# A change to a kernel

A Trainium2 kernel in raw Bass. Each change is traced through the code before it is run; then its result is given, and at the end why.

## The inputs

From the reference program:

~~~python
D_MODEL = 1024
BATCH = 1
SEQ = 128
DEPTH = 2
DEC_BATCH = 1
DEC_SEQ = 512
PAST_LEN = 128
GRID_W = 64
RET_HEADS = 4
RET_DK = 128
RET_DV = 256
RET_QK_W = RET_HEADS * RET_DK
RET_V_W = RET_HEADS * RET_DV
RET_CHUNK = 128
NA_HEADS = 8
NA_DH = 64
NA_W = NA_HEADS * NA_DH
NA_WIN_H = 8
NA_WIN_W = 16
Q_BLOCK = 128
D_FF = -(-8 * D_MODEL // (3 * 256)) * 256
ROPE_BASE = 10000.0
EPS = 1e-6
IN_WIDTHS = (RET_QK_W, RET_QK_W, RET_V_W, RET_V_W, NA_W, NA_W, NA_W)
IN_WIDTH = sum(IN_WIDTHS)
kernel_name = 'hybrid_retention_natten_diffusion_step'
_drawn_inputs = setup_inputs
def setup_inputs(seed: int = 0) -> dict:
    key = jax.random.key(seed)
    ks = jax.random.split(key, 24)
    f32 = jnp.float32
    nrm = lambda k, shape, s: jax.random.normal(k, shape, f32) * s
    gamma0 = 1.0 - 2.0 ** (-5.0 - np.arange(RET_HEADS, dtype=np.float32))
    logit0 = jnp.asarray(np.log(gamma0 / (1.0 - gamma0)), f32)
    return {
        'x_prompt': nrm(ks[0], (BATCH, SEQ, D_MODEL), 1.0),
        'x_sample': nrm(ks[1], (DEC_BATCH, DEC_SEQ, D_MODEL), 1.0),
        'cache_na_k': nrm(ks[2], (DEC_BATCH, DEPTH, PAST_LEN, NA_HEADS, NA_DH), 1.0),
        'cache_na_v': nrm(ks[3], (DEC_BATCH, DEPTH, PAST_LEN, NA_HEADS, NA_DH), 1.0),
        'state_ret': nrm(ks[4], (DEC_BATCH, DEPTH, 2, RET_HEADS, RET_DK, RET_DV), 0.5),
        'c': nrm(ks[5], (DEC_BATCH, D_MODEL), 1.0),
        'c_ctx': nrm(ks[6], (D_MODEL,), 1.0),
        'w_ada': nrm(ks[7], (DEPTH, D_MODEL, 6 * D_MODEL), 0.5 * D_MODEL ** -0.5),
        'b_ada': nrm(ks[8], (DEPTH, 6 * D_MODEL), 0.01),
        'norm_pre_mix': 1.0 + nrm(ks[9], (DEPTH, D_MODEL), 0.05),
        'norm_post_mix': 1.0 + nrm(ks[10], (DEPTH, D_MODEL), 0.05),
        'norm_pre_ffn': 1.0 + nrm(ks[11], (DEPTH, D_MODEL), 0.05),
        'norm_post_ffn': 1.0 + nrm(ks[12], (DEPTH, D_MODEL), 0.05),
        'w_in': nrm(ks[13], (DEPTH, D_MODEL, IN_WIDTH), D_MODEL ** -0.5),
        'ret_decay_logit': logit0[None, None, :] + nrm(ks[14], (DEPTH, 2, RET_HEADS), 0.1),
        'ret_gn_gain': 1.0 + nrm(ks[15], (DEPTH, RET_V_W), 0.05),
        'na_rpb': nrm(ks[16], (DEPTH, NA_HEADS, 2 * NA_WIN_H - 1, 2 * NA_WIN_W - 1), 0.02),
        'w_ret_out': nrm(ks[17], (DEPTH, RET_V_W, D_MODEL), RET_V_W ** -0.5),
        'w_na_out': nrm(ks[18], (DEPTH, NA_W, D_MODEL), NA_W ** -0.5),
        'w_gate': nrm(ks[19], (DEPTH, D_MODEL, 2 * D_MODEL), D_MODEL ** -0.5),
        'w_o': nrm(ks[20], (DEPTH, D_MODEL, D_MODEL), D_MODEL ** -0.5),
        'w_ffn_gate': nrm(ks[21], (DEPTH, D_MODEL, D_FF), D_MODEL ** -0.5),
        'w_ffn_up': nrm(ks[22], (DEPTH, D_MODEL, D_FF), D_MODEL ** -0.5),
        'w_ffn_down': nrm(ks[23], (DEPTH, D_FF, D_MODEL), D_FF ** -0.5),
    }
def setup_inputs(seed=0):
    import zlib
    import numpy as np
    out = dict(_drawn_inputs(seed))
    spreads = {}
    factors = {'norm_post_ffn': 2.787, 'na_rpb': 45.981}
    for name, (base, spread) in spreads.items():
        noise = np.random.default_rng([zlib.crc32(name.encode()), seed]).standard_normal(out[name].shape)
        drawn = base * np.exp(spread * noise) if base else spread * noise
        out[name] = __import__('jax').numpy.asarray(drawn.astype(out[name].dtype))
    for name, factor in factors.items():
        out[name] = (out[name] * factor).astype(out[name].dtype)
    return out
~~~

## The kernel

This version passes the check below. Parts that the changes do not touch are left out, as marked.

~~~python
from contextlib import ExitStack
import numpy as np
import concourse.bass as bass
from concourse import mybir
P = 128
D = 1024
KD = D // P
NS, NP_ = 512, 128
T = NS + NP_
HALF = T // 2
DEPTH = 2
RH, DV = 4, 256
NPAIR = 4
GW, GR = 64, 8
WIN = 16
DFF = 2816
FB = DFF // 256
ADA = 6 * KD
SLAB = 1024
RING, MORE = 4, 4
AHEAD = 3
TILES = T // P
CUT = 3 * P
PER_LAYER = 138
SLABS = DEPTH * PER_LAYER
NARROW, WIDE, W_O, LAST = 46, 56, 64, 130
ADA_RING = 4
EPS = 1e-6
K_SCALE = P ** -0.5
Q_SCALE = 64 ** -0.5
BIG = 1e30
# ... lines 32 to 34 left out
ACT = mybir.ActivationFunctionType
ALU = mybir.AluOpType
N_PRE_MIX, N_POST_MIX, N_PRE_FFN, N_POST_FFN, GN, B_ADA = (KD * i for i in range(6))
NPAR = 11 * KD
SH1, SC1, G1, SH2, SC2, G2 = (KD * i for i in range(6))
ADA_ORDER = [a + c for c in range(KD) for a in (SC1, SH1)] + [a + c for a in (G1, SC2, SH2, G2) for c in range(KD)]
BLOCKS = [(0, 2, 0), (0, 3, 1), (1, 3, 1), (2, 2, 2)]
KIND_W = [256, 384, 256]
KIND_AT = [0, 384, 896]
STRIP_AT = [128, 0, 0]
BIASW = 1280
PLACE = [{0: 1, 1: 2, "ctx": 0}, {0: 1, 1: 2, 2: 3, "ctx": 0}, {2: 1, 3: 2, 1: 3, "ctx": 0}, {2: 1, 3: 2, "ctx": 0}]
STEPS = NPAIR * 5
DIAG, CTX_DIAG = 384, 896
ORDER = (4, 0, 1, 2, 3)
RELW = 2 * NS
class Tally:
    def __init__(self, step=1):
        self.step, self.count = step, 0
    def add(self, n=1):
        self.count += n * self.step
    def value(self, more=0):
        return self.count + more * self.step
class Units(Tally):
    def __init__(self, eng, tiles, ready, free):
        super().__init__()
        self.eng, self.tiles, self.ready, self.free = eng, tiles, ready, free
    def tile(self, back=0):
        return self.tiles[(self.count - back) % 2]
    def take(self):
        self.eng.wait_ge(self.free[self.count % 2], self.count // 2)
        return self.tile()
    def give(self, instruction):
        instruction.then_inc(self.ready, 1)
        self.add()
    def get(self):
        self.eng.wait_ge(self.ready, self.count + 1)
        return self.tile()
    def release(self, instruction):
        instruction.then_inc(self.free[self.count % 2], 1)
        self.add()
    def wait_released(self, back):
        self.eng.wait_ge(self.free[(self.count - back) % 2], (self.count - back) // 2 + 1)
def build(nc, x_in, w_main, w_first, w_ada, params, decay, state_in, ctx_k, ctx_v, biases, ccol, cvec,
# ... lines 79 to 81 left out
    with ctx:
        arena0 = -(-nc.sbuf_base // 32) * 32
        room = nc.sbuf_usable_end - arena0
        nc.alloc_sbuf_tensor("arena", [P, (room - 64) // 4], F32)
        top = [0]
        def at(name, shape, offset, dt=F32):
            return nc.alloc_sbuf_tensor_at(name, shape, dt, offset=arena0 + offset)
        def fixed(name, shape, dt=F32):
            n = int(np.prod(shape[1:])) * (2 if dt == F16 else 4)
            t = at(name, shape, top[0], dt)
            top[0] += -(-n // 32) * 32
            return t
        def sem(name):
            return ctx.enter_context(nc.semaphore(name))
# ... lines 96 to 108 left out
        NL = DEPTH * 2 * RH
        lg = fixed("lg", [P, NL])
        nlg = fixed("nlg", [P, NL])
        lt = fixed("lt", [P, 6, NL])
        zh = fixed("zh", [P, 2])
        mod = fixed("mod", [P, DEPTH, 6 * KD, 2])
# ... lines 115 to 126 left out
        Z = top[0]
        class Map:
            def __init__(self, start):
                self.p = Z + start
            def __call__(self, name, shape, dt=F32):
                n = int(np.prod(shape[1:])) * (2 if dt == F16 else 4)
                t = at(name, shape, self.p, dt)
                self.p += -(-n // 32) * 32
                assert self.p <= room, (name, self.p, room)
                return t
        B = KD * T * 4
# ... lines 138 to 168 left out
        HI, LO = (0, 3), (1, 2)
# ... lines 170 to 201 left out
        xu = u0("xu", [P, TILES, D])
        xt = at("xt", [P, KD, T], Z)
        wf = [at(f"first{k}", [P, 2 * D], k * 2 * D * 4) if k < 5 else u0(f"first{k}", [P, 2 * D]) for k in range(KD)]
        mrows = u0("mrows", [P, 512])
# ... lines 206 to 222 left out
        unit = [ctx.enter_context(nc.psum_tensor(f"unit{i}", [P, 2, 512], F32)) for i in range(2)]
        sc = [ctx.enter_context(nc.psum_tensor(f"sc{i}", [P, 512], F32)) for i in range(2)]
        tp = [ctx.enter_context(nc.psum_tensor(f"tp{i}", [P, 512], F32)) for i in range(2)]
        def sems(names):
            return [sem(n) for n in names.split()]
        w_in, w_hi, w_lo = ([sem(f"{n}{i}") for i in range(RING + MORE)] for n in ("w_in", "w_hi", "w_lo"))
        first_in = [sem(f"first_in{k}") for k in range(KD)]
        cc_ready, sums_ready, rows_1, rows_2, turned = sems("cc_ready sums_ready rows_1 rows_2 turned")
        early_in, csb_in, zv_ready = sems("early_in csb_in zv_ready")
        ada_more = [sem(f"ada_more{i}") for i in range(ADA_RING)]
        unit_ready = sem("unit_ready")
        unit_free = [sem(f"unit_free{i}") for i in range(2)]
        unit_hi, const_in, cv_load, const_set, ada_done, cs_ready, mod_ready = sems("unit_hi const_in cv_load const_set ada_done cs_ready mod_ready")
        ss_ready, rt_ready, rr_ready, xn_ready, xs_ready = sems("ss_ready rt_ready rr_ready xn_ready xs_ready")
        tr_ready, tr_free, hmh_ready, hm_ready, z_ready, zh_ready, hm0_ready = sems("tr_ready tr_free hmh_ready hm_ready z_ready zh_ready hm0_ready")
        wo_done, gm_ready, rows_out, gains_in = sems("wo_done gm_ready rows_out gains_in")
        yv_ready, ysd_ready, yn_scaled, x_saved, x_back = sems("yv_ready ysd_ready yn_scaled x_saved x_back")
        lg_e, lg_z, dst_ready, dexp_ready, swap_ready, roped, qk_hi, qk_ready = sems("lg_e lg_z dst_ready dexp_ready swap_ready roped qk_hi qk_ready")
        qd_full, qd_hi, qd_ready, s0_in, s0_hi, s0_ready = sems("qd_full qd_hi qd_ready s0_in s0_hi s0_ready")
        sc_ready, p_full, p_hi, p_ready, kt_ready, kz_hi, kz_ready = sems("sc_ready p_full p_hi p_ready kt_ready kz_hi kz_ready")
# ... lines 243 to 254 left out
        def f32(ap):
            return ap.bitcast(F32)
        def halves(ap):
            return ap.rearrange("p (a b) -> p a b", a=2)
        def flat(ap):
            return ap.rearrange("p a b -> p (a b)")
        def heads_of(ap, pairs=2):
            return ap.rearrange("p (t q h n) -> p t q h n", q=pairs, h=2, n=64)
        def whole(u, to, special):
            if special:
                return [(u[:, 0, 0:CUT], to[:, 0:CUT]), (u[:, 1, 0:T - CUT], to[:, CUT:T])]
            return [(u[:, :, 0:HALF], halves(to))]
        STREAMS = ((0, slice(0, NS)), (1, slice(NS, T)))
        BIAS_AT = [slice(KIND_AT[n], KIND_AT[n] + KIND_W[n] + P) for n in range(3)]
        EARLY, CONSTS = 16 * 4, 16 * 3
        def width(v):
            return (BLOCKS[v % 5][1] + 1) * P if v % 5 < 4 else P
        def pieces(p, j):
            return min(32, -(-(j + 1) * 33 // 5)) if p < NPAIR - 1 else min(32, -(-(j + 1) * 32 // 7))
        LIN_AT = [[1, 2, 3, 4]] * (NPAIR - 1) + [[1, 3, 5, 6]]
        def halves_at(i):
            return [(p, h) for p in range(NPAIR) for h in range(4) if p * 5 + LIN_AT[p][h] == i]
        AV_AT = [slice(256, 512), slice(0, 256), slice(256, 384)]
        def weighed_at(i):
            return [(p, group) for p in range(NPAIR) for group in range(3) if p * 5 + (3, 5, 6)[group] == i]
        def sums_at(i):
            return [(p, half) for p in range(NPAIR) for half in range(2) if p * 5 + (4, 7)[half] == i]
        SPLIT_AT = (3, 6, 8, 11, 13, 16, 20)
        AV_HALF = [(slice(256, 512), slice(0, 256)), (slice(0, 384), slice(256, T))]
        slot, turn_of, prior = [], [], []
        last, uses = [-1] * (RING + MORE), [0] * (RING + MORE)
        for i in range(SLABS):
            j = i % PER_LAYER
            may = range(2) if NARROW <= j < WIDE else range(RING) if j < WIDE or LAST <= j < LAST + 4 else range(RING, RING + MORE) if j >= LAST - 2 else range(RING + MORE)
            s_ = min(may, key=lambda n: (last[n], n < RING))
            uses[s_] += 1
            slot.append(s_); turn_of.append(uses[s_]); prior.append(last[s_])
            last[s_] = i
        def banks(i):
            return tp if i % 2 else sc
        def by_two(i):
            return i >= TILES and (i // TILES != 2 or i % TILES >= 2)
        def halves_of(i):
            return sum(by_two(n) for n in range(i + 1))
        slab_done = []
        @block.tensor
        def _(pe):
            U = Units(pe, unit, unit_ready, unit_free)
            slabs, heads, lins, downs, tiles = (Tally() for _ in range(5))
            def product(out, a, b, first, last):
                pe.matmul(out, a[0], b[0], start=first, stop=False)
                pe.matmul(out, a[0], b[1], start=False, stop=False)
                return pe.matmul(out, a[1], b[0], start=False, stop=last)
            def linear(w, acts, chunks, wait_chunk=None):
                u = U.take()
                for k in range(chunks):
                    if wait_chunk:
                        wait_chunk(k)
                    a, n, f, z = w(k), HALF, k == 0, k == chunks - 1
                    xs = [[t[:, k, h * n:(h + 1) * n] for t in acts] for h in range(2)]
                    for h in range(2):
                        pe.matmul(u[:, h, 0:n], a[0], xs[h][0], start=f, stop=False)
                        pe.matmul(u[:, h, 0:n], a[0], xs[h][1], start=False, stop=False)
                    for h in range(2):
                        mm = pe.matmul(u[:, h, 0:n], a[1], xs[h][0], start=False, stop=z)
                U.give(mm)
            def slab(cols):
                i = slabs.count
                pe.wait_ge(w_lo[slot[i]], turn_of[i])
                slabs.add()
                hi, lo = (t[slot[i]][:, :].rearrange("p (k n) -> p k n", n=cols) for t in (wh, wl))
                return lambda k, c=0: (hi[:, k, c:c + P], lo[:, k, c:c + P]), hi, lo
            def slab_over(n=1):
                slab_done.extend([(unit_ready, U.count)] * n)
            def column(wait_chunk=None):
                w, _, _ = slab(P)
                linear(w, (hmh, hml), KD, wait_chunk)
                slab_over()
            def values():
                parts = [slab(256)[1:] for _ in range(2)]
                for tiles in (range(4), range(4, 5)):
                    u = U.take()
                    for t in tiles:
                        out = u[:, t % 4 // 2, t % 2 * 256:t % 2 * 256 + 256]
                        for k in range(KD):
                            a = [m[:, k, t * P:(t + 1) * P] for m in (hmh, hml)]
                            hi, lo = parts[k // 4]
                            mm = product(out, a, (hi[:, k % 4, :], lo[:, k % 4, :]), k == 0, k == KD - 1)
                    U.give(mm)
                slab_over(2)
            def turn_tile():
                i = tiles.count
                pe.wait_ge(xs_ready, i + 1)
                if i >= 2:
                    pe.wait_ge(tr_free, i - 1)
                if by_two(i - 2):
                    pe.wait_ge(zv_ready, halves_of(i - 2))
                of = xu[:, i, :] if i < TILES else xs[i % 2][:, :]
                for c in range(KD):
                    mm = pe.transpose(banks(i)[c // 4][:, c % 4 * P:(c % 4 + 1) * P], of[:, c * P:(c + 1) * P], ident[:, :])
                mm.then_inc(tr_ready, 1)
                tiles.add()
            def first_columns(norm):
                units = []
                for n in range(2):
                    w, _, _ = slab(P)
                    u = U.take()
                    units.append((u, w))
                    U.add()
                    for k in range(KD):
                        if n == 0 and k % 4 == 0:
                            pe.wait_ge(hm_ready, norm * 2 * TILES + 5 + k // 4)
                        if n == 0 and k == 4:
                            turn_tile()
                        product(u[:, 0, 0:CUT], w(k), [t[:, k, 0:CUT] for t in (hmh, hml)], k == 0, k == KD - 1)
                turn_tile()
                for n, (u, w) in enumerate(units):
                    for k in range(KD):
                        if n == 0 and k % 4 == 0:
# ... lines 374 to 376 left out
                    slab_done.append((unit_ready, U.count - 1 + n))
            pe.wait_ge(const_set, 1)
            pe.wait_ge(cc_ready, 1)
            for k in range(KD):
# ... lines 381 to 384 left out
                if k == 4:
                    pe.wait_ge(early_in, EARLY)
                for _ in range((0, 0, 0, 0, 2, 2, 1, 0)[k]):
                    turn_tile()
# ... lines 389 to 410 left out
            for l in range(DEPTH):
                def turn_head():
                    pe.wait_ge(yn_scaled, heads.count)
                    pe.wait_ge(p_full, heads.count * 5)
                    u = U.take()
                    for t in range(TILES):
                        for c in range(2):
                            out = u[:, c, t * P:(t + 1) * P] if t < 4 else sc[0][:, c * P:(c + 1) * P]
                            mm = pe.transpose(out, y[:, t, c * P:(c + 1) * P], ident[:, :])
                    U.give(mm)
# ... lines 421 to 433 left out
                    def score(n):
                        i = ORDER[n]
                        if n == 0:
                            pe.wait_ge(yret_ready, heads.count)
                        if n >= 2:
                            pe.wait_ge(p_full, heads.count * 5 + n - 1)
                        w = NS if i < 4 else P
                        keys = [t[:, i * P:(i + 1) * P] for t in (kh, kl)]
                        qrs = [t[:, 0:NS] if i < 4 else t[:, NS:T] for t in (qh, ql)]
                        product(sc[n % 2][:, 0:w], keys, qrs, True, True).then_inc(sc_ready, 1)
# ... lines 444 to 489 left out
                lin, av = U.tile(), U.tile(1)
# ... lines 491 to 530 left out
                def turn(i):
                    j = i % 5
                    tiles = [BLOCKS[j][0] + n for n in range(BLOCKS[j][1])] + ["ctx"] if j < 4 else [4]
                    for hh in range(2):
                        g = (l * STEPS + i) * 2 + hh
                        pe.wait_ge(d_ready, g + 1)
                        if g >= 2:
                            pe.wait_ge(pt_ready, g - 1)
                        for n, t in enumerate(tiles):
                            to = PLACE[j][t] if j < 4 else 0
                            mm = pe.transpose(tp[hh][:, to * P:(to + 1) * P], s[:, hh, n * P:(n + 1) * P], ident[:, :])
                        mm.then_inc(t_ready, 1)
# ... lines 543 to 548 left out
                    def vals(t):
                        return (cv_ if t == "ctx" else nv[:, t])[:, p, hh * 2:hh * 2 + 2, :].rearrange("p b n -> p (b n)")
# ... lines 551 to 629 left out
                def down_tile(u, b, t, weights, first, last):
                    for n in range(2):
                        hi, lo = weights[n]
                        for k in range(2):
                            mm = product(u[:, n, :], [m[:, b % 2, k, t * P:(t + 1) * P] for m in (hidh, hidl)],
                                         (hi[:, k, :], lo[:, k, :]), first and k == 0, last and k == 1)
                    return mm
                def down(b):
                    pe.wait_ge(hid_ready, downs.value(1) * 2)
                    weights = [slab(512)[1:] for _ in range(2)]
                    for t in range(TILES):
                        u = U.take()
                        U.give(down_tile(u, b, t, weights, True, True))
                    slab_over(2)
                    downs.add()
# ... lines 645 to 674 left out
            def weights(i):
                if prior[i] >= 0:
                    sp.wait_ge(*slab_done[prior[i]])
                if i % PER_LAYER == WIDE:
                    l = i // PER_LAYER
                    sp.wait_ge(pt_done, (l + 1) * 6 * NPAIR)
                    sp.wait_ge(av_free, (l + 1) * 4 * NPAIR)
                    for n in range(2):
                        sp.wait_ge(nk_saved[n], (l + 1) * NPAIR // 2 * 16)
                sp.dma_start(raw[slot[i]][:, :], w_main[i]).then_inc(w_in[slot[i]], 16)
# ... lines 685 to 693 left out
        def _(g):
            g.memset(epsc[:, :], EPS).then_inc(const_set, 1)
            g.dma_start(x[:, :, :], x_in).then_inc(x_back, 16)
            for to, of in ((lt[:, 5, :], decay), (ident[:, :], ident_in), (par[:, :, :], params), (zpos[:, :], zpos_in)):
                g.dma_start(to, of).then_inc(early_in, 16)
            for to, of in ((rel[:, :], rel_in), (pos[:, :, :], pos_in), (rope[:, :, :], rope_in)):
                g.dma_start(to, of).then_inc(const_in, 16)
            adas = Tally()
            def modulation(n):
                for _ in range(n):
                    i = adas.count
                    if i >= ADA_RING:
                        g.wait_ge(ada_done, i - ADA_RING + 1)
                    g.dma_start(ada[i % ADA_RING][:, :], w_ada[i]).then_inc(ada_more[i % ADA_RING], 16)
                    adas.add()
# ... lines 709 to 742 left out
                def gains_on_all(which):
                    g.dma_start(gains[:, :, :], g_rows[l, which].unsqueeze(0).broadcast_to([P, 2, D])).then_inc(gains_in, 16)
# ... lines 745 to 777 left out
        def _(act):
            U = Units(act, unit, unit_ready, unit_free)
            slabs, heads, lins, squares, tiles, hids = (Tally() for _ in range(6))
            def split(n=1):
                for _ in range(n):
                    i = slabs.count
                    if i < SLABS:
                        act.wait_ge(w_in[slot[i]], turn_of[i] * 16)
                        act.activation(wh[slot[i]][:, :], raw[slot[i]][:, :], ACT.Copy).then_inc(w_hi[slot[i]], 1)
                        slabs.add()
            def hi_of_unit(out, view, scale=1.0):
                act.activation(out, view, ACT.Copy, scale=scale).then_inc(unit_hi, 1)
            def root(of, spare, ss, rt, t):
                act.activation(spare, of, ACT.Square, accum_out=ss[:, t:t + 1]).then_inc(ss_ready, 1)
                squares.add()
                act.wait_ge(ss_ready, squares.count)
                act.activation(rt[:, t:t + 1], ss[:, t:t + 1], ACT.Sqrt, bias=epsc[:, 0:1], scale=1.0 / D).then_inc(rt_ready, 1)
            def modulated(t, scale, shift):
                i = tiles.count
                n = 1 if t == TILES - 1 else 0
                act.wait_ge(tr_ready, i + 1)
                if i > TILES:
                    act.wait_ge(hm_ready, 2 * (i - TILES) - 1)
                for c in range(4 if by_two(i) else KD):
                    if c == 4:
                        act.wait_ge(hm_ready, 2 * (i - TILES))
                    a = act.activation(zs[:, c, :], banks(i)[c // 4][:, c % 4 * P:(c % 4 + 1) * P], ACT.Identity,
                                       scale=scale[:, c, n:n + 1], bias=shift[:, c, n:n + 1])
                a.then_inc(tr_free, 1)
                act.wait_ge(tr_free, i + 1)
                act.activation(hmh[:, 0:4, t * P:(t + 1) * P], zs[:, 0:4, :], ACT.Copy).then_inc(hmh_ready, 1)
                if by_two(i):
                    act.wait_ge(zv_ready, halves_of(i))
                act.activation(hmh[:, 4:8, t * P:(t + 1) * P], zs[:, 4:8, :], ACT.Copy).then_inc(hmh_ready, 1)
                tiles.add()
            def head_root():
                act.wait_ge(yv_ready, heads.count)
                act.activation(y_sd[:, :], y_mv[:, :, 1], ACT.Sqrt, bias=epsc[:, 0:1]).then_inc(ysd_ready, 1)
            act.wait_ge(cv_load, 16)
            act.activation(cc[:, :, :], cc[:, :, :], ACT.Silu).then_inc(cc_ready, 1)
            act.wait_ge(const_set, 1)
            act.wait_ge(lg_z, 1)
            act.activation(lt[:, 0, :], lt[:, 1, :], ACT.Exp, scale=-1.0).then_inc(lg_e, 1)
            act.wait_ge(x_back, 16)
            for t in range(TILES):
                root(x[:, t, :], xu[:, t, :], ss2, rt2, t)
            for t in range(TILES):
                if t == TILES - 1:
                    split(2)
                act.wait_ge(tr_ready, t + 1)
                for c in range(2):
                    a = act.activation(xt[:, c * 4:c * 4 + 4, t * P:(t + 1) * P],
                                       banks(t)[c][:, :].rearrange("p (c n) -> p c n", c=4), ACT.Copy)
                a.then_inc(tr_free, 1)
                tiles.add()
            act.wait_ge(sums_ready, 1)
            for n in range(2):
                a = act.activation(mrows[32 * n:32 * n + 2, :], unit[0][32 * n:32 * n + 2, 0, :], ACT.Copy)
            a.then_inc(rows_1, 1)
            for c in range(KD):
                act.wait_ge(z_ready, c + 1)
                act.activation(hmh[:, c, :], xt[:, c, :], ACT.Copy).then_inc(zh_ready, 1)
            split(2)
            act.wait_ge(const_in, CONSTS)
            for l in range(DEPTH):
                for h in range(RH):
                    act.wait_ge(dst_ready, heads.count + 1)
                    if heads.count:
                        act.wait_ge(p_full, heads.count * 5)
                    act.activation(dst[:, :], dst[:, :], ACT.Exp)
                    at_f, at_b = (l * 2 * RH + d * RH + h for d in range(2))
                    for d, a_ in enumerate((at_f, at_b)):
                        act.activation(xf[:, d, :], pos[:, d, :], ACT.Exp, scale=lg[:, a_:a_ + 1])
                    for d, a_ in enumerate((at_f, at_b)):
                        a = act.activation(zh[:, d:d + 1], zpos[:, d:d + 1], ACT.Exp, scale=lg[:, a_:a_ + 1])
                    a.then_inc(dexp_ready, 1)
                    if h:
                        head_root()
                    for n, (to, sw, scale) in enumerate(((qs, qsw, 1.0), (ks, ksw, K_SCALE))):
                        u = U.get()
                        for of, part in whole(u, to[:, :], l and h == 0):
                            a = act.activation(part, of, ACT.Copy, scale=scale)
                        U.release(a)
                        if l or h or n:
                            split()
                        act.drain()
                        act.activation(sw[0:64, :], to[64:P, 0:NS], ACT.Copy)
# ... lines 865 to 884 left out
                    for d in range(2):
                        act.activation(kz[:, d, :], tp[0][:, 0:P], ACT.Copy, scale=zh[:, d:d + 1])
                    act.drain()
                    act.activation(kzh[:, :, :], kz[:, :, :], ACT.Copy).then_inc(kz_hi, 1)
                    def p_split(n):
                        act.wait_ge(p_full, heads.count * 5 + n + 1)
                        i = ORDER[n]
                        w = NS if i < 4 else P
                        act.activation(ph[:, i * NS:i * NS + w], pst[:, n % 2, 0:w], ACT.Copy).then_inc(p_hi, 1)
                    def gate_c(c):
                        u = U.get()
                        U.release(act.activation(halves(sg[:, c, :]), u[:, :, 0:HALF], ACT.Silu))
# ... lines 897 to 916 left out
                def high_parts(of):
                    for c in of:
                        act.activation(yrh[:, c, :], yret[:, c, :], ACT.Copy).then_inc(yr_hi, 1)
# ... lines 920 to 937 left out
                def keys_of_context(p, view):
                    act.wait_ge(nk_saved[p % 2], p // 2 * 16)
                    act.activation(nkst[:, p % 2, :], view, ACT.Copy).then_inc(nkst_ready, 1)
                def negative_biases(p, kind):
                    for hh in range(2):
                        at_ = BIAS_AT[kind]
                        act.wait_ge(bias_in[hh][kind], (l * NPAIR + p + 1) * 16)
                        act.activation(bias[hh][:, at_], bias[hh][:, at_], ACT.Copy, scale=-1.0).then_inc(bias_ready, 1)
                for to, scale in ((nqk[0][0], -Q_SCALE), (nqk[0][2], 1.0)):
                    u = U.get()
                    if scale == 1.0:
                        keys_of_context(l * NPAIR, u[:, 1, 192:HALF])
                    hi_of_unit(halves(to[:, :]), u[:, :, 0:HALF], scale)
                    U.add()
                    split(1 if scale != 1.0 else 2)
                for n in range(2):
                    ps = slice(n * 2, n * 2 + 2)
# ... lines 955 to 966 left out
                    if n == 0:
# ... lines 968 to 972 left out
                        negative_biases(0, 0)
                        act.activation(flag_a[:, :], epsc[:, :], ACT.Exp)
                lin, av = U.tile(), U.tile(1)
                def half_column(p, h):
                    view = lin[:, lins.count % 2, 0:HALF]
                    act.wait_ge(lin_ready, lins.count + 1)
                    if p == NPAIR - 1:
                        act.activation(gate4[:, h // 2, h % 2 * HALF:(h % 2 + 1) * HALF], view, ACT.Copy).then_inc(lin_free[lins.count % 2], 1)
                    else:
                        if h == 3:
                            keys_of_context(l * NPAIR + p + 1, view[:, 192:HALF])
                        act.activation(nqk[(p + 1) % 2][h // 2 * 2][:, h % 2 * HALF:(h % 2 + 1) * HALF], view, ACT.Copy,
                                       scale=-Q_SCALE if h < 2 else 1.0).then_inc(lin_hi, 1)
                    lins.add()
                def turned_high(i, hh):
                    p, j = divmod(i, 5)
                    group, n = (0, 0, 1, 1, 2)[j], width(j)
                    act.wait_ge(t_ready, (l * STEPS + i) * 2 + hh + 1)
                    if l or p:
                        act.wait_ge(pt_done, (l * NPAIR + p - 1) * 6 + group * 2 + hh + 1)
                    to = pth[hh][:, group, j % 2, 0:n] if j < 4 else pch[hh][:, :]
                    act.activation(to, tp[hh][:, 0:n], ACT.Copy).then_inc(pt_hi, 1)
                for i in range(STEPS + 3):
# ... lines 996 to 998 left out
                    if i < STEPS:
                        n = width(j)
                        for hh in range(2):
                            v = j * 2 + hh
                            act.wait_ge(s_ready, (l * STEPS + i) * 2 + hh + 1)
                            act.activation(s[:, hh, 0:n], s[:, hh, 0:n], ACT.Exp, bias=nmax[:, v:v + 1], scale=-1.0,
                                           accum_out=sums[:, v:v + 1]).then_inc(e_ready, 1)
                    if 1 <= i <= STEPS:
# ... lines 1007 to 1032 left out
                for J in range(2):
                    for n in range(2 if J == 0 else 0, 4):
                        u = U.get()
                        U.release(act.activation(halves(gate4[:, n, :]), u[:, :, 0:HALF], ACT.Sigmoid))
                        split(2 if J or n == 2 else 1)
                    if J == 0:
                        U.add(4)
# ... lines 1040 to 1080 left out
                for t in range(TILES + 1):
                    if t < TILES:
                        U.add()
                        U.wait_released(1)
                        if l == 0 and t >= 2:
                            act.wait_ge(tr_ready, tiles.count)
                        root(mix[:, t, :], xs[(tiles.count + min(t, 1)) % 2][:, :], ss1, rt1, t)
                    if l == 0 and t >= 1:
# ... lines 1089 to 1095 left out
        def _(dve):
            U = Units(dve, unit, unit_ready, unit_free)
            slabs, heads, lins, roots, hids, tiles, tiles_z, his, adas, layer, lows, merges = (Tally() for _ in range(12))
            def split(n=1):
                for _ in range(n):
                    i = slabs.count
                    if i < SLABS:
                        dve.wait_ge(w_hi[slot[i]], turn_of[i])
                        dve.tensor_tensor(wl[slot[i]][:, :], raw[slot[i]][:, :], f32(wh[slot[i]][:, :]), ALU.subtract)\
                           .then_inc(w_lo[slot[i]], 1)
                        slabs.add()
            def low_of_merged(c):
                merges.add()
                dve.wait_ge(m_hi, merges.count)
                lo(ml[:, c, :], merged[:, c, :], mh[:, c, :]).then_inc(m_ready, 1)
            def lo(out, full, hi):
                return dve.tensor_tensor(out, full, f32(hi), ALU.subtract)
            def wait_hi():
                his.add()
                dve.wait_ge(unit_hi, his.count)
            def inverse(rr, rt, t):
                roots.add()
                dve.wait_ge(rt_ready, roots.count)
                dve.reciprocal(rr[:, t:t + 1], rt[:, t:t + 1]).then_inc(rr_ready, 1)
                dve.wait_ge(rr_ready, roots.count)
            def residual(of, to, t):
                inverse(rr1, rt1, t)
                a = dve.scalar_tensor_tensor(out=to, in0=of, scalar=rr1[:, t:t + 1], in1=gains[:, 1 if t == TILES - 1 else 0, :],
                                             op0=ALU.mult, op1=ALU.mult)
                return a
            def add_residual(of, t):
                dve.drain()
                dve.tensor_tensor(x[:, t, :], x[:, t, :], of, ALU.add).then_inc(xn_ready, 1)
            def scaled(t):
                inverse(rr2, rt2, t)
                i = tiles.count
                if i >= TILES:
                    dve.wait_ge(tr_ready, i - 1)
                dve.tensor_scalar(xs[i % 2][:, :] if i >= TILES else xu[:, t, :], x[:, t, :], rr2[:, t:t + 1], None, ALU.mult)\
                   .then_inc(xs_ready, 1)
                tiles.add()
            def modulated(t, scale, shift):
                i = tiles_z.count
                n = 1 if t == TILES - 1 else 0
                if by_two(TILES + i):
                    dve.wait_ge(tr_ready, TILES + i + 1)
                    if i:
                        dve.wait_ge(hm_ready, 2 * i)
                    for c in range(4, 8):
                        a = dve.tensor_scalar(zs[:, c, :], banks(TILES + i)[1][:, (c - 4) * P:(c - 3) * P], scale[:, c, n:n + 1],
                                              shift[:, c, n:n + 1], ALU.mult, ALU.add)
                    a.then_inc(zv_ready, 1)
                    dve.wait_ge(zv_ready, halves_of(TILES + i))
                for half in (slice(0, 4), slice(4, 8)):
                    lows.add()
                    dve.wait_ge(hmh_ready, lows.count)
                    lo(hml[:, half, t * P:(t + 1) * P], zs[:, half, :], hmh[:, half, t * P:(t + 1) * P]).then_inc(hm_ready, 1)
                tiles_z.add()
            def decays():
                dve.tensor_scalar(lt[:, 2, :], lt[:, 5, :], -1.0, None, ALU.mult)
                dve.drain()
                dve.tensor_tensor(lt[:, 1, :], lt[:, 5, :], lt[:, 2, :], ALU.max).then_inc(lg_z, 1)
                dve.wait_ge(lg_e, 1)
                dve.tensor_scalar(lt[:, 2, :], lt[:, 0, :], 2.0, None, ALU.add)
                dve.drain()
                dve.reciprocal(lt[:, 2, :], lt[:, 2, :])
                dve.drain()
                dve.tensor_tensor(lt[:, 2, :], lt[:, 0, :], lt[:, 2, :], ALU.mult)
                dve.drain()
                dve.tensor_tensor(lt[:, 3, :], lt[:, 2, :], lt[:, 2, :], ALU.mult)
                dve.drain()
                dve.tensor_scalar(lt[:, 4, :], lt[:, 3, :], 1.0 / 15, None, ALU.mult)
                for n in (13, 11, 9, 7, 5, 3):
                    dve.drain()
                    dve.scalar_tensor_tensor(out=lt[:, 4, :], in0=lt[:, 4, :], scalar=1.0 / n, in1=lt[:, 3, :], op0=ALU.add, op1=ALU.mult)
                dve.drain()
                dve.scalar_tensor_tensor(out=lt[:, 4, :], in0=lt[:, 4, :], scalar=1.0, in1=lt[:, 2, :], op0=ALU.add, op1=ALU.mult)
                dve.tensor_scalar(lt[:, 5, :], lt[:, 5, :], 0.0, None, ALU.min)
                dve.drain()
                dve.scalar_tensor_tensor(out=lg[:, :], in0=lt[:, 4, :], scalar=-2.0, in1=lt[:, 5, :], op0=ALU.mult, op1=ALU.add)
                dve.drain()
                dve.tensor_scalar(nlg[:, :], lg[:, :], -1.0, None, ALU.mult)
                dve.drain()
# ... lines 1179 to 1191 left out
            def scales(l, parts):
                dve.drain()
                for out, part, gain, plus in parts:
                    a = dve.scalar_tensor_tensor(out=out[:, l], in0=mod[:, l, part:part + KD, :], scalar=plus,
                                                 in1=par[:, l, gain:gain + KD].unsqueeze(2).broadcast_to([P, KD, 2]),
                                                 op0=ALU.add, op1=ALU.mult)
                a.then_inc(mod_ready, 1)
                dve.drain()
            def scales_mix(l):
                scales(l, ((am1, SC1, N_PRE_MIX, 1.0),))
            def scales_ffn(l):
                scales(l, ((am2, SC2, N_PRE_FFN, 1.0), (gm1, G1, N_POST_MIX, 0.0), (gm2, G2, N_POST_FFN, 0.0)))
                dve.memset(flag[:, :], 0.0).then_inc(gm_ready, 1)
            def head_stats():
                U.wait_released(2)
                U.wait_released(1)
                for t in range(TILES):
                    dve.bn_stats(y_stats[:, t, :], y[:, t, :])
                dve.drain()
                for t in range(TILES):
                    a = dve.bn_aggr(y_mv[:, t, :], y_stats[:, t, :])
                a.then_inc(yv_ready, 1)
            def head_scaled():
                dve.wait_ge(ysd_ready, heads.count)
                dve.reciprocal(y_rs[:, :], y_sd[:, :])
                dve.drain()
                for t in range(TILES):
                    a = dve.tensor_scalar(y[:, t, :], y[:, t, :], y_mv[:, t, 0:1], y_rs[:, t:t + 1], ALU.subtract, ALU.mult)
                a.then_inc(yn_scaled, 1)
            def head_norm(h):
                u = U.get()
                if h == 0 and layer.count:
                    dve.wait_ge(x_saved, layer.count * 16)
                gain = [par[:, layer.count, GN + h * 2 + c:GN + h * 2 + c + 1] for c in range(2)]
                for c in range(2):
                    a = dve.scalar_tensor_tensor(out=yret[:, h * 2 + c, 0:NS], in0=u[:, c, :], scalar=gain[c],
                                                 in1=sg[:, c, 0:NS], op0=ALU.mult, op1=ALU.mult)
                U.release(a)
                for c in range(2):
                    a = dve.scalar_tensor_tensor(out=yret[:, h * 2 + c, NS:T], in0=sc[0][:, c * P:(c + 1) * P], scalar=gain[c],
                                                 in1=sg[:, c, NS:T], op0=ALU.mult, op1=ALU.mult)
                a.then_inc(yret_ready, 1)
            dve.wait_ge(early_in, EARLY)
            decays()
            for t in range(TILES):
                scaled(t)
            split(2)
            dve.wait_ge(sums_ready, 1)
            for n in range(2, 4):
                a = dve.tensor_copy(mrows[32 * n:32 * n + 2, :], unit[0][32 * n:32 * n + 2, 0, :])
            a.then_inc(rows_2, 1)
            dve.wait_ge(turned, 1)
            for half in range(2):
                of = slice(half * KD, half * KD + KD)
                dve.tensor_tensor(mod[:, 0, of, :].rearrange("p (a c) n -> p a (c n)", a=2), unit[1 - half][:, :, 0:KD],
                                  par[:, 0, B_ADA + half * KD:B_ADA + half * KD + KD].rearrange("p (a c) -> p a c", a=2).unsqueeze(3).broadcast_to([P, 2, 4, 2]), ALU.add)
            scales_mix(0)
            dve.wait_ge(tr_free, TILES)
            for c in range(KD + 1):
                if c < KD:
                    for i, cols in STREAMS:
                        a = dve.tensor_scalar(xt[:, c, cols], xt[:, c, cols], am1[:, 0, c, i:i + 1], mod[:, 0, SH1 + c, i:i + 1],
                                              ALU.mult, ALU.add)
                    a.then_inc(z_ready, 1)
                if c >= 1:
                    dve.wait_ge(zh_ready, c)
                    lo(hml[:, c - 1, :], xt[:, c - 1, :], hmh[:, c - 1, :]).then_inc(hm0_ready, 1)
            split(2)
            dve.wait_ge(const_in, CONSTS)
            for l in range(DEPTH):
                for h in range(RH):
                    at_f, at_b = (l * 2 * RH + d * RH + h for d in range(2))
                    dve.tensor_scalar(dst[:, :], rel[:, :], nlg[:, at_b:at_b + 1], None, ALU.mult)
                    dve.drain()
                    dve.scalar_tensor_tensor(out=dst[:, :], in0=rel[:, :], scalar=lg[:, at_f:at_f + 1], in1=dst[:, :],
                                             op0=ALU.mult, op1=ALU.min).then_inc(dst_ready, 1)
                    if h:
                        head_stats()
                    dve.wait_ge(dexp_ready, heads.count + 1)
                    for at_ in (DIAG, CTX_DIAG):
                        dve.tensor_tensor(dst[:, at_:at_ + P], dst[:, at_:at_ + P], ident[:, :], ALU.add)
                    if h:
                        head_scaled()
                    for n, (a, b) in enumerate(((qs, qsw), (ks, ksw))):
                        U.add()
                        if l or h or n:
                            split()
                        if h and n:
                            head_norm(h - 1)
                        dve.wait_ge(swap_ready, heads.count * 2 + n + 1)
                        dve.tensor_tensor(a[:, 0:NS], a[:, 0:NS], rope[:, 0, :], ALU.mult)
                        dve.tensor_tensor(b[:, :], b[:, :], rope[:, 1, :], ALU.mult)
# ... lines 1284 to 1303 left out
                    def decay_(n):
                        i = ORDER[n]
                        dve.wait_ge(sc_ready, heads.count * 5 + n + 1)
                        w, at_ = (NS, DIAG - P * i) if i < 4 else (P, CTX_DIAG)
                        dve.tensor_tensor(pst[:, n % 2, 0:w], sc[n % 2][:, 0:w], dst[:, at_:at_ + w], ALU.mult)\
                           .then_inc(p_full, 1)
                    def p_lo(n):
                        i = ORDER[n]
                        w = NS if i < 4 else P
                        dve.wait_ge(p_hi, heads.count * 5 + n + 1)
                        lo(pl[:, i * NS:i * NS + w], pst[:, n % 2, 0:w], ph[:, i * NS:i * NS + w]).then_inc(p_ready, 1)
# ... lines 1315 to 1332 left out
                def low_parts(of):
                    for c in of:
                        dve.wait_ge(yr_hi, l * KD + c + 1)
                        lo(yrl[:, c, :], yret[:, c, :], yrh[:, c, :]).then_inc(yr_ready, 1)
                head_stats()
                head_scaled()
                for j in range(2):
# ... lines 1340 to 1350 left out
                    for c in range(4):
# ... lines 1352 to 1354 left out
                        split()
                        if l == 0 and (c < 3 or j == 0):
                            modulation(2 if j == 0 or c else 1)
                dve.drain()
                dve.memset(flag[:, :], 0.0).then_inc(merged_ready, KD)
                for to, hi, scale in ((nqk[0][1], nqk[0][0], -Q_SCALE), (nqk[0][3], nqk[0][2], 1.0)):
                    u = U.get()
                    wait_hi()
                    U.release(dve.scalar_tensor_tensor(out=halves(to[:, :]), in0=u[:, :, 0:HALF], scalar=scale,
                                                       in1=f32(halves(hi[:, :])), op0=ALU.mult, op1=ALU.subtract))
                    split(1 if scale != 1.0 else 2)
                for n in range(2):
                    ps = slice(n * 2, n * 2 + 2)
# ... lines 1368 to 1383 left out
                lin, av = U.tile(), U.tile(1)
                dve.drain()
                def half_column(p, h):
                    if p < NPAIR - 1:
                        hi, to = (nqk[(p + 1) % 2][h // 2 * 2 + i][:, h % 2 * HALF:(h % 2 + 1) * HALF] for i in range(2))
                        dve.wait_ge(lin_hi, l * 12 + p * 4 + h + 1)
                        dve.scalar_tensor_tensor(out=to, in0=lin[:, lins.count % 2, 0:HALF], scalar=-Q_SCALE if h < 2 else 1.0,
                                                 in1=f32(hi), op0=ALU.mult, op1=ALU.subtract).then_inc(lin_free[lins.count % 2], 1)
                    lins.add()
                def turned_low(i, hh):
                    j = i % 5
                    group, n = (0, 0, 1, 1, 2)[j], width(j)
                    hi, to = (m[hh][:, group, j % 2, 0:n] for m in (pth, ptl)) if j < 4 else (pch[hh][:, :], pcl[hh][:, :])
                    dve.wait_ge(pt_hi, (l * STEPS + i) * 2 + hh + 1)
                    lo(to, tp[hh][:, 0:n], hi).then_inc(pt_ready, 1)
                def normalise(i, hh):
                    v, n, g = i % 5 * 2 + hh, width(i % 5), (l * STEPS + i) * 2 + hh
                    dve.wait_ge(e_ready, g + 1)
                    dve.reciprocal(rsum[:, v:v + 1], sums[:, v:v + 1]).then_inc(r_ready, 1)
                    dve.wait_ge(r_ready, g + 1)
                    dve.tensor_scalar(s[:, hh, 0:n], s[:, hh, 0:n], rsum[:, v:v + 1], None, ALU.mult).then_inc(d_ready, 1)
# ... lines 1405 to 1440 left out
                for J in range(2):
                    for n in range(2 if J == 0 else 0, 4):
                        U.add()
                        split(2 if J or n == 2 else 1)
                        if l == 0:
                            modulation((2, 0)[n - 2] if J == 0 else (1, 1, 1, 0)[n])
# ... lines 1447 to 1531 left out
def slabs_of(w, cols, rows=KD):
    K, N = w.shape
    return w.reshape(K // P // rows, rows, P, N // cols, cols).transpose(3, 0, 2, 1, 4).reshape(-1, P, rows * cols)
def feature_major(v):
    return np.swapaxes(v.reshape(*v.shape[:-1], KD, P), -1, -2)
# ... lines 1537 to 1576 left out
def constants():
    t = np.arange(NS)
    t = t % GR * GW + t // GR
    inv = 10000.0 ** (-np.arange(32, dtype=np.float32) / 32)
    ang = np.concatenate([(t // GW).astype(np.float32)[:, None] * inv, (t % GW).astype(np.float32)[:, None] * inv], 1).T
    cos, sin = np.cos(ang), np.sin(ang)
    rope = np.stack([np.concatenate([cos, cos]), np.concatenate([-sin, sin])], 1).astype(np.float32)
    p, i, j = np.arange(P)[:, None], np.arange(P)[None, :], np.arange(CTX_DIAG)[None, :]
    rel = np.concatenate([(j % GR - p % GR) * GW + (j // GR - DIAG // GR) - p // GR, i - p], 1).astype(np.float16)
    pos = np.broadcast_to(np.stack([t + 1, NS - t])[None], (P, 2, NS)).astype(np.float16)
    zpos = np.concatenate([P - 1 - p, p], 1).astype(np.float32)
    return dict(rope=rope, rel=rel, pos=pos, zpos=zpos, ident=np.eye(P, dtype=np.float32))
def kernel(**inputs):
# ... lines 1590 to 1614 left out
    for name in list(arrays):
        arrays[name] = np.ascontiguousarray(arrays[name])
        args.append(nc.dram_tensor(name, arrays[name].shape, mybir.dt.from_np(arrays[name].dtype), kind="ExternalInput").ap())
    args += [nc.dram_tensor(name, shape, F32, kind="ExternalOutput").ap() for name, shape in outs.items()]
    args.append(nc.dram_tensor("x_keep", (P, TILES, D), F32, kind="Internal").ap())
    args.append(nc.dram_tensor("g_rows", (DEPTH, 2, 2, D), F32, kind="Internal").ap())
# ... lines 1621 to 1629 left out
~~~

## The check

Each version is built for the chip and then run in the instruction-level simulator with its race detector on. The run must end, and the outputs must be finite and agree with the reference within bounds. A version can fail by a data race, a semaphore race, a deadlock, NaN or inf, wrong values, a read of memory that it has not written, or a refusal by the build. The simulator fills memory that was never written with NaN and refuses most reads of bytes that still belong to an earlier tile.

## Change 1, to the kernel above

~~~diff
--- before.py
+++ after.py
@@ -293,7 +293,7 @@
         def banks(i):
             return tp if i % 2 else sc
         def by_two(i):
-            return i >= TILES and (i // TILES != 2 or i % TILES >= 2)
+            return i < TILES or i // TILES != 2 or i % TILES >= 2
         def halves_of(i):
             return sum(by_two(n) for n in range(i + 1))
         slab_done = []
@@ -347,7 +347,7 @@
                 pe.wait_ge(xs_ready, i + 1)
                 if i >= 2:
                     pe.wait_ge(tr_free, i - 1)
-                if by_two(i - 2):
+                if i >= 2 and by_two(i - 2):
                     pe.wait_ge(zv_ready, halves_of(i - 2))
                 of = xu[:, i, :] if i < TILES else xs[i % 2][:, :]
                 for c in range(KD):
@@ -815,9 +815,7 @@
                 act.activation(y_sd[:, :], y_mv[:, :, 1], ACT.Sqrt, bias=epsc[:, 0:1]).then_inc(ysd_ready, 1)
             act.wait_ge(cv_load, 16)
             act.activation(cc[:, :, :], cc[:, :, :], ACT.Silu).then_inc(cc_ready, 1)
-            act.wait_ge(const_set, 1)
-            act.wait_ge(lg_z, 1)
-            act.activation(lt[:, 0, :], lt[:, 1, :], ACT.Exp, scale=-1.0).then_inc(lg_e, 1)
+            act.wait_ge(const_set, 2)
             act.wait_ge(x_back, 16)
             for t in range(TILES):
                 root(x[:, t, :], xu[:, t, :], ss2, rt2, t)
@@ -825,10 +823,8 @@
                 if t == TILES - 1:
                     split(2)
                 act.wait_ge(tr_ready, t + 1)
-                for c in range(2):
-                    a = act.activation(xt[:, c * 4:c * 4 + 4, t * P:(t + 1) * P],
-                                       banks(t)[c][:, :].rearrange("p (c n) -> p c n", c=4), ACT.Copy)
-                a.then_inc(tr_free, 1)
+                act.activation(xt[:, 0:4, t * P:(t + 1) * P], banks(t)[0][:, :].rearrange("p (c n) -> p c n", c=4), ACT.Copy)\
+                   .then_inc(tr_free, 1)
                 tiles.add()
             act.wait_ge(sums_ready, 1)
             for n in range(2):
@@ -838,6 +834,8 @@
                 act.wait_ge(z_ready, c + 1)
                 act.activation(hmh[:, c, :], xt[:, c, :], ACT.Copy).then_inc(zh_ready, 1)
             split(2)
+            act.wait_ge(lg_z, 1)
+            act.activation(lt[:, 0, :], lt[:, 1, :], ACT.Exp, scale=-1.0).then_inc(lg_e, 1)
             act.wait_ge(const_in, CONSTS)
             for l in range(DEPTH):
                 for h in range(RH):
@@ -1231,11 +1229,13 @@
                     a = dve.scalar_tensor_tensor(out=yret[:, h * 2 + c, NS:T], in0=sc[0][:, c * P:(c + 1) * P], scalar=gain[c],
                                                  in1=sg[:, c, NS:T], op0=ALU.mult, op1=ALU.mult)
                 a.then_inc(yret_ready, 1)
-            dve.wait_ge(early_in, EARLY)
-            decays()
             for t in range(TILES):
                 scaled(t)
+            for t in range(TILES):
+                dve.wait_ge(tr_ready, t + 1)
+                dve.tensor_copy(xt[:, 4:8, t * P:(t + 1) * P], banks(t)[1][:, :].rearrange("p (c n) -> p c n", c=4)).then_inc(zv_ready, 1)
             split(2)
+            dve.wait_ge(early_in, EARLY)
             dve.wait_ge(sums_ready, 1)
             for n in range(2, 4):
                 a = dve.tensor_copy(mrows[32 * n:32 * n + 2, :], unit[0][32 * n:32 * n + 2, 0, :])
@@ -1257,6 +1257,7 @@
                     dve.wait_ge(zh_ready, c)
                     lo(hml[:, c - 1, :], xt[:, c - 1, :], hmh[:, c - 1, :]).then_inc(hm0_ready, 1)
             split(2)
+            decays()
             dve.wait_ge(const_in, CONSTS)
             for l in range(DEPTH):
                 for h in range(RH):
~~~

### Trace

1. The diff, hunk by hunk.
 - `by_two`: now also true for i = 0..4, which shifts every `halves_of` value.
 - `turn_tile`: the `zv_ready` wait is guarded by `i >= 2`.
 - Scalar start: `const_set` wait goes from 1 to 2. The `lg_z` wait and the Exp into `lt[:, 0]` are removed here.
 - Scalar evacuation: only `banks(t)[0]` goes to `xt[:, 0:4]`, with `tr_free`.
 - Scalar, after the second `split(2)`: the `lg_z` wait, the Exp and `lg_e` return.
 - Vector start: `early_in` and `decays()` leave the front. Five `tensor_copy` from `banks(t)[1]` to `xt[:, 4:8]` are added with `zv_ready`, and `early_in` follows the first `split(2)`.
 - Vector, after its second `split(2)`: `decays()`.

2. `by_two` and `halves_of`, with TILES = 5. Tiles 0..4 now count, so `halves_of(0)` = 1 and `halves_of(4)` = 5. Tiles 5..9 have i // 5 = 1 and count, giving 10 at tile 9. Tiles 10 and 11 are excluded, and tile 12 gives 11. The old values were lower by 5 from tile 5 on. Vector's new loop posts exactly 5 on `zv_ready` before `modulated` posts any, so the waits `dve.wait_ge(zv_ready, halves_of(TILES + i))` and `act.wait_ge(zv_ready, halves_of(i))` meet the right increments. Every increment comes from Vector. The count closes.

3. Can `turn_tile` overwrite a bank that Vector still reads? For i = 2 it waits `tr_free` >= 1 and `zv_ready` >= `halves_of(0)` = 1. Both readers of `sc[0]` and `sc[1]` for tile 0 have then finished. For i = 4 it waits 3 and 3, which is tile 2. For i = 5 it waits `tr_free` >= 4 and `zv_ready` >= 4, which is tile 3 in `tp`. For i = 6 the values are 5 and 5. For i = 0 and 1 nothing earlier used the banks by these lines. The guard also avoids `by_two(-2)` being true under the new formula, where `halves_of(-2)` would be 0 and harmless anyway. Closed.

4. Do Scalar and Vector collide in PSUM? Scalar reads `banks(t)[0]` and Vector reads `banks(t)[1]`. `sc` and `tp` are four separate [P, 512] fp32 tensors of 2 KiB per partition, one bank each. If Vector is at tile 0 and Scalar at tile 1, they touch `sc[1]` and `tp[0]`, again apart. The PSUM page requires two engines to stay off one bank and quadrant, and they do. A Vector read from PSUM to SBUF in fp32 is legal, and both sides have shape [P, 4, 128].

5. Who orders `xt`? Scalar writes chunks 0..3, and Vector waits `tr_free` >= 5 before the in-place modulation. Chunks 4..7 are Vector's own writes. Is a same-engine read after write open there? The Vector page says program order alone does not protect it, but `scales_mix(0)` runs `dve.drain()` at both ends of `scales` between the copies and the modulation. Scalar's later read of `xt[:, c, :]` waits `z_ready`. Closed.

6. The moved `early_in`. `scaled(t)` reads `x` and `rr2`; `x` is covered because `rt_ready` follows Scalar's `x_back` wait. `ident` is used by PE after `pe.wait_ge(early_in, EARLY)`. `par` is first read after the `rows_2` and `turned` part, behind the moved wait. `lt[:, 5]` is read in `decays()`, later still. Closed.

7. Does moving `decays()` close a cycle? Scalar performs its second `split(2)` before waiting `lg_z`. Vector's second `split(2)` needs those `w_hi` values, which come first. Then `decays()` posts `lg_z`, Scalar posts `lg_e`, and Vector finishes `lg` and `nlg`. Scalar's reads of `lg` in head 0 follow `dst_ready`, posted after `decays()`. No cycle here. The first `split(2)` on Scalar sits before `tr_ready` for tile 4, and Vector reaches its own split after its fifth copy, so the two agree.

8. `const_set`. Scalar now waits `act.wait_ge(const_set, 2)` before its first `root`. The only printed increment is `g.memset(epsc[:, :], EPS).then_inc(const_set, 1)`, executed once at the head of the gpsimd block. Could another increment make 2? The printed Vector start, including the new loop, posts only `zv_ready`, `xs_ready`, `w_lo`, `rows_2` and the like. The printed Scalar start posts none. No hunk adds an increment. The old Scalar wait and the PE wait are both `const_set` >= 1, and `epsc`, the tile Scalar needs, is fully covered by that 1. Parts of the gpsimd block and of Vector's `modulation` are left out, so a hidden second increment cannot be excluded, but no printed line shows one.

9. The consequence if the semaphore stays at 1. Scalar stops before `act.wait_ge(x_back, 16)` and never issues Square or Sqrt, so `rt_ready` stays 0. Vector stops in `inverse` inside `scaled(0)` at `dve.wait_ge(rt_ready, 1)`, so `xs_ready` stays 0. PE has `cc_ready`, since the Silu precedes the bad wait, and proceeds to k = 4, where `turn_tile` waits `xs_ready` >= 1 for ever. The weight splits never start. No engine on this path can raise `const_set` afterwards.

10. Weighing. The split evacuation, the bank handover and the moved decay chain all close. The riskiest new data access, Vector's read of `banks(t)[1]`, is closed by the `tr_ready` wait and the guarded `zv_ready` wait. The remaining fault is a threshold of 2 against one printed increment of 1. It is met on every schedule, at the very start. The forecast is a hang, with a left-out second increment as the only way past it.

Verdict before the run: it deadlocks (chance of passing: 17 in 100).

### Result

The version deadlocked.

~~~text
DeadlockException: Deadlock detected!
simulate(): machine quiescent with 52 timeline(s) still parked — deadlock:
  core 0 I-15921: parked on SemWait { wait: SyncWait { sync_type: semaphore, id: 144, ant_name: Some("unit_ready"), wait_mode: sem_ge_imm, wait_value: Some(1), wait_reg: None }, receive_overhead_ns: 0 }
  core 0 I-16480: parked on SemWait { wait: SyncWait { sync_type: semaphore, id: 165, ant_name: Some("hm0_ready"), wait_mode: sem_ge_imm, wait_value: Some(8), wait_reg: None }, receive_overhead_ns: 8 }
  core 0 I-16813: parked on SemWait { wait: SyncWait { sync_type: semaphore, id: 150, ant_name: Some("const_set"), wait_mode: sem_ge_imm, wait_value: Some(2), wait_reg: None }, receive_overhead_ns: 4 }
  core 0 I-19231: parked on SemWait { wait: SyncWait { sync_type: semaphore, id: 155, ant_name: Some("rt_ready"), wait_mode: sem_ge_imm, wait_value: Some(1), wait_reg: None }, receive_overhead_ns: 7 }
[cut]
~~~

## Trying a fix

Steps 8 and 9 found this fault. The message's `const_set` wait for 2 is Scalar's changed line; `rt_ready` at 1 is Vector's `inverse` behind it. The list is cut. One printed memset raises `const_set` once, so the threshold must return to 1, which already covers `epsc`.

~~~diff
--- before.py
+++ after.py
@@ -816,5 +816,5 @@
             act.wait_ge(cv_load, 16)
             act.activation(cc[:, :, :], cc[:, :, :], ACT.Silu).then_inc(cc_ready, 1)
-            act.wait_ge(const_set, 2)
+            act.wait_ge(const_set, 1)
             act.wait_ge(x_back, 16)
             for t in range(TILES):
~~~

With the threshold at 1, the `epsc` memset releases Scalar, whose `root` calls raise `rt_ready` and free Vector's `scaled`. The split evacuation and the moved `decays()` stay. `halves_of(4)` = 5 matches Vector's five copies, and `lg_z` and `lg_e` follow both second splits, so no new cycle appears. The remaining risk is a left-out line that uses `tp`, `sc` or `zv_ready` under the old counts, hidden so far by the early stop. Chance of passing: 88 in 100.

The patched version passed the check.

The run confirms that the early stop is gone and that no second fault shows in the check; the patched version was not run on a chip. The patch cures the fault: the wait for 1 still puts the memset of `epsc` before Scalar's Sqrt. It gives up only the raised threshold. The split evacuation and the moved `decays()` stay, though no run tested either alone.

## Why change 1 failed

The deciding rule comes from counting the increments in the code: a wait above all the increments that are ever posted does not end. Before the change the threshold equalled the one printed increment, which follows the memset of `epsc`, so the wait ended and also ordered the read of the bias. A chip would hang too; the Trainium skill's "Debugging Trainium Hangs" lists unsatisfiable semaphore waits as a cause.

The trace in hindsight. The forecast was right, by the real cause. Step 8 decided it. It left open a second increment in lines left out, and the deadlock closes that doubt. Step 9's stops of Scalar and Vector match the message. Its claim that PE waits on `xs_ready` at k = 4 rests partly on lines left out and is not in the uncut part of the message.

The patched version keeps the split evacuation and the moved `decays()` and passes, which agrees with the closings in steps 2 to 7. The counts recounted there hold: `halves_of` gives 5 at tile 4, 10 at tile 9 and 11 at tile 12, and the bank handover waits are 1/1, 3/3, 4/4 and 5/5.

To carry over. When a change edits a wait's threshold or the increments of its semaphore, count in the whole new program the increments that can come before that wait has ended, and compare the sum with the threshold. Here one printed `then_inc(const_set, 1)` met a wait for 2.
